# Hybrid layer with gated linear attention, state-space scan and gated feed-forward

A Trainium2 kernel in Tile, and a series of changes to it. Each change is traced through the code, then its result is given.

The kernel normalises 512 sequence rows and 256 context rows, modulates them with `ada` columns, and projects them for four gated linear attention heads and four state-space groups. It then merges both branches through gates and ends with a gated feed-forward part and a final normalisation. Apart from the `ada` blocks, each weight block is loaded into a `raw` tile and split into an F32R high part and a low part, and each product with such a block is three matmuls into PSUM banks of the tags `mm` and `sm`. Long-lived tiles lie in `cst`; start-up tiles lie in `st`, which closes before the pools `pj` and `ch` open. The framework's dependency tracking and the slots of each tag order the engines, while `tc.high_priority()` steers the schedule and `tc.issue_after` adds order edges on one engine.

## The inputs

The reference program's inputs, by name, type and shape:

~~~text
x: float32 [1, 512, 1024]
c: float32 [1, 1024]
ctx: float32 [1, 256, 1024]
c_ctx: float32 [1024]
w_ada: float32 [1, 1024, 6144]
b_ada: float32 [1, 6144]
norm1_w: float32 [1, 1024]
w_in: float32 [1, 1024, 10336]
gla_up_f: float32 [1, 16, 512]
gla_bias_f: float32 [1, 512]
gla_up_b: float32 [1, 16, 512]
gla_bias_b: float32 [1, 512]
gla_norm_w: float32 [1, 256]
conv_w: float32 [1, 4, 3072]
conv_b: float32 [1, 3072]
dt_bias_f: float32 [1, 32]
dt_bias_b: float32 [1, 32]
a_log_f: float32 [1, 32]
a_log_b: float32 [1, 32]
d_skip: float32 [1, 32]
ssm_norm_w: float32 [1, 2048]
w_pa: float32 [1, 1024, 1024]
w_pb: float32 [1, 2048, 1024]
w_out: float32 [1, 1024, 1024]
norm2_w: float32 [1, 1024]
w_gate: float32 [1, 1024, 2816]
w_up: float32 [1, 1024, 2816]
w_down: float32 [1, 2816, 1024]
final_norm_w: float32 [1024]
~~~

## The kernel

This version passes the check below. Parts that the changes do not touch are left out, as marked.

~~~python
from contextlib import ExitStack, nullcontext
import concourse.bass as bass
import concourse.tile as tile
from concourse import mybir
from concourse._compat import with_exitstack
F32 = mybir.dt.float32
F32R = mybir.dt.float32r
I32 = mybir.dt.int32
U8 = mybir.dt.uint8
AF = mybir.ActivationFunctionType
ALU = mybir.AluOpType
P = 128
D = 1024
KD = D // P
SEQ = 512
CTX = 256
NT = SEQ + CTX
NCH = SEQ // P
D_FF = 2816
NFF = D_FF // P
HEADS = 4
DK = 128
DV = 256
GROUPS = 4
HPG = 8
EPS = 1e-6
TAU = 16.0
GRID = 64
C_Q, C_K, C_V, C_R, C_LRF, C_LRB = 0, 512, 1024, 2048, 3072, 3088
C_Z, C_XS, C_BM, C_CM, C_DTF, C_DTB = 3104, 5152, 7200, 7712, 8224, 8256
C_GA, C_GB = 8288, 9312
V_CS, V_BADA, V_N1, V_N2, V_CW, V_CB = 0, 16, 64, 72, 80, 176
V_TOT = 200
R_GN, R_DS, R_DTB, R_AL, R_SN, R_FN, R_N2 = 0, 256, 288, 352, 416, 2464, 3488
R_TOT = 4512
M_ID, M_LE, M_GE, M_GT, M_LT, M_ONE = range(6)
M_TOT = 6
LEVELS = (1, 2, 4, 8, 16, 32, 64)
def weight_plan():
    plan = []
    def blk(key, src, r0, nk, c0, nc):
        plan.append((key, src, r0, nk, c0, nc))
    for b in range(4):
# ... lines 44 to 47 left out
    def some_late(n):
        for _ in range(n):
            if late:
                j = late.pop(0)
                blk(("ada", j), "w_ada", 0, 8, j * P, P)
    def gla(h):
        blk(("q", h), "w_in", 0, 8, C_Q + h * DK, P)
        blk(("k", h), "w_in", 0, 8, C_K + h * DK, P)
        for kh in range(2):
            blk(("v", h, kh), "w_in", kh * 512, 4, C_V + h * DV, DV)
        for kh in range(2):
            blk(("r", h, kh), "w_in", kh * 512, 4, C_R + h * DV, DV)
    def ssd(g):
        blk(("bm", g), "w_in", 0, 8, C_BM + g * P, P)
        blk(("cm", g), "w_in", 0, 8, C_CM + g * P, P)
        for j in range(4):
            blk(("xs", g, j), "w_in", 0, 8, C_XS + g * 512 + j * P, P)
        for c in range(2):
            for kh in range(2):
                blk(("z", g, c, kh), "w_in", kh * 512, 4, C_Z + g * 512 + c * 256, 256)
    def pa(pr):
        for c in range(4):
            blk(("pa", pr, c), "w_pa", pr * 512, 4, c * 256, 256)
    def pb(g):
        for c in range(4):
            blk(("pb", g, c), "w_pb", g * 512, 4, c * 256, 256)
# ... lines 74 to 101 left out
PLAN = weight_plan()
WIDX = {b[0]: i for i, b in enumerate(PLAN)}
WSHAPE = {b[0]: (b[3], b[5]) for b in PLAN}
@with_exitstack
def hybrid_layer_kernel(ctx: ExitStack, tc: tile.TileContext, x, xc, wts, vec, rows, up, msk, lvl, out):
    nc = tc.nc
    PSUM = bass.MemoryType.PSUM
    DRAM = bass.MemoryType.DRAM
    top = ctx.enter_context(tc.tile_pool(name="top", bufs=1, side="right"))
    top.tile([P, 120], F32, name="top_pad")
    cst = ctx.enter_context(tc.tile_pool(name="cst", bufs=1))
    cst.tile([P, 104], F32, name="low_pad")
    wp = ctx.enter_context(tc.tile_pool(name="wp", bufs=2))
    sml = ctx.enter_context(tc.tile_pool(name="sml", bufs=2))
    ps = ctx.enter_context(tc.tile_pool(name="ps", bufs=4, space=PSUM))
    dr = ctx.enter_context(tc.tile_pool(name="dr", bufs=1, space=DRAM))
    def mm_bank(name):
        return ps.tile([P, 512], F32, tag="mm", name=name)
    def sm_bank(name):
        return ps.tile([P, 512], F32, tag="sm", name=name)
    vecs = cst.tile([P, V_TOT], F32, name="vecs")
    nc.scalar.dma_start(vecs, vec)
    mkr = cst.tile([P, 5, P], F32R, name="mkr")
    idt = cst.tile([P, P], F32, name="idt")
    le8 = cst.tile([P, P], U8, name="le8")
    one = cst.tile([P, 1], F32, name="one")
    nc.vector.memset(one, 1.0)
    rsm = cst.tile([P, R_DTB], F32, name="rsm")
    nc.gpsimd.dma_start(rsm, rows[0:1, 0:R_DTB].to_broadcast([P, R_DTB]))
    ident = idt[:, :]
    negh = cst.tile([P, 4], F32, name="negh")
    nc.vector.memset(negh, -0.5)
    def rstd_of(ss, n, name):
        w = ss.shape[1]
        v = sml.tile([P, w], F32, tag="rv", name=f"rv_{name}", bufs=4)
        nc.vector.tensor_scalar(v, ss, 1.0 / n, EPS, ALU.mult, ALU.add)
        r = sml.tile([P, w], F32, tag="rr", name=f"rr_{name}", bufs=4)
        nc.gpsimd.tensor_tensor(r, v, negh[:, 0:w], ALU.pow)
        return r
    def load_raw(key):
        nk, ncol = WSHAPE[key]
        t = wp.tile([P, nk, ncol], F32, tag="raw", name="raw_" + "_".join(map(str, key)), bufs=3)
        nc.sync.dma_start(t, wts[WIDX[key]].rearrange("p (k c) -> p k c", k=nk))
        return t
    split_pool = [False]
    in_start = [False]
    def split_w(key, hi, lo, row=None):
        with nullcontext() if in_start[0] else tc.high_priority():
            raw = load_raw(key)
            if row is not None:
                nc.gpsimd.tensor_tensor(raw[:, 0, :], raw[:, 0, :], row, ALU.mult)
            nc.scalar.activation(hi, raw, AF.Copy)
            (nc.gpsimd if split_pool[0] else nc.vector).tensor_tensor(lo, raw, hi.bitcast(F32), ALU.subtract)
        return hi, lo
    ahead = {}
    def load_w(key, row=None):
        if key in ahead:
            return ahead.pop(key)
        nk, ncol = WSHAPE[key]
        nm = "_".join(map(str, key))
        hi = wp.tile([P, nk, ncol], F32R, tag="whi", name="whi_" + nm)
        lo = wp.tile([P, nk, ncol], F32R, tag="wlo", name="wlo_" + nm)
        return split_w(key, hi, lo, row)
    def mm3(out_, aH, aL, bH, bL, start, stop):
        nc.tensor.matmul(out_, aH, bH, start=start, stop=False)
        nc.tensor.matmul(out_, aH, bL, start=False, stop=False)
        nc.tensor.matmul(out_, aL, bH, start=False, stop=stop)
    cs = cst.tile([P, KD, 2], F32, name="cs")
    ada = cst.tile([P, 48, 2], F32, name="ada")
    nc.vector.memset(ada, 0.0)
    def ada_bias(j, pt, w):
        nc.vector.tensor_tensor(ada[:, j, 0:w], pt[:, 0:w], vecs[:, V_BADA + j:V_BADA + j + 1].to_broadcast([P, w]), ALU.add)
    mix = ExitStack()
    hp = ExitStack()
    hpool = hp.enter_context(tc.tile_pool(name="hp", bufs=1, side="right"))
    hH = hpool.tile([P, KD, NT], F32R, name="hH")
    hL = hpool.tile([P, KD, NT], F32R, name="hL")
    s1 = cst.tile([P, KD, 2], F32, name="s1")
    with tc.tile_pool(name="st", bufs=1) as st:
        tcs = st.tile([P, KD, 2], F32, name="tcs")
# ... lines 182 to 184 left out
        nc.vector.scalar_tensor_tensor(cs, tcs, 1.0, craw, ALU.add, ALU.mult)
        nc.vector.tensor_scalar(cs, cs, 0.5, None, ALU.mult)
        csw = st.tile([P, KD, 32], F32, name="csw")
        nc.gpsimd.memset(csw, 0.0)
        nc.gpsimd.tensor_copy(csw[:, :, 0:2], cs)
        xs_ = [st.tile([P, D], F32, name=f"xt_{i}") for i in range(6)]
        xnT = st.tile([P, KD, NT], F32, name="xnT")
        mk = st.tile([P, M_TOT, P], F32, name="mk")
        def load_aw(b):
            ts = []
            for i in range(2):
                n = WIDX[("ada0", b, 2 * i)]
                raw = st.tile([P, 4, 512], F32, tag="aw", name=f"aw_{b}_{i}", bufs=6)
                nc.sync.dma_start(raw.rearrange("p (j k) c -> p j (k c)", j=2), wts[n:n + 2].rearrange("j p c -> p j c"))
                ts.append(raw)
            return ts
        def load_x(i):
            nc.sync.dma_start(xs_[i], x[i * P:(i + 1) * P, :] if i < 4 else xc[(i - 4) * P:(i - 3) * P, :])
        aw = [None] * 4
        nc.sync.dma_start(mk, msk)
        nc.vector.tensor_copy(idt, mk[:, M_ID, :])
        nc.gpsimd.tensor_copy(mkr, mk[:, 1:6, :])
        nc.gpsimd.tensor_copy(le8, mk[:, M_LE, :])
        sel = st.tile([P, 2], F32, name="sel")
        nc.vector.tensor_tensor(sel, mk[:, M_ID, 0:2], mk[:, M_ID, 32:34], ALU.add)
        for q in (64, 96):
            nc.vector.tensor_tensor(sel, sel, mk[:, M_ID, q:q + 2], ALU.add)
        for i in range(6):
            load_x(i)
        for b in range(4):
            aw[b] = load_aw(b)
        in_start[0] = True
        for key in (("misc",), ("q", 0)):
            ahead[key] = load_w(key)
        in_start[0] = False
        def ada_first(b):
            pt = sm_bank(f"ada_{b}")
            for k in range(KD):
                q = slice(32 * (k % 4), 32 * (k % 4) + 32)
                nc.tensor.matmul(pt[q, :], csw[:, k, :], aw[b][k // 4][:, k % 4, :], start=(k < 4), stop=(k >= 4))
            with tc.high_priority():
                ar = st.tile([P, 512], F32, tag="ar", name=f"ar_{b}", bufs=2)
                nc.scalar.activation(ar, pt, AF.Copy)
                pt = sm_bank(f"adaT_{b}")
                for j in range(4):
                    nc.tensor.matmul(pt[:, 2 * j:2 * j + 2], ar[:, j * P:(j + 1) * P], sel, start=True, stop=True)
                pv = pt[:, 0:8].rearrange("p (c j t) -> p c j t", c=2, t=2)
                k0 = 2 * b
                for c in range(2):
                    j0 = 8 * c + k0
                    nc.vector.tensor_tensor(ada[:, j0:j0 + 2, :], pv[:, c],
                                            vecs[:, V_BADA + j0:V_BADA + j0 + 2].unsqueeze(2).to_broadcast([P, 2, 2]), ALU.add)
                nc.vector.scalar_tensor_tensor(
                    s1[:, k0:k0 + 2, :], ada[:, 8 + k0:10 + k0, :], 1.0,
                    vecs[:, V_N1 + k0:V_N1 + k0 + 2].unsqueeze(2).to_broadcast([P, 2, 2]), ALU.add, ALU.mult)
        def h_of(b):
            for k in (2 * b, 2 * b + 1):
                for w, t0, n in ((0, 0, SEQ), (1, SEQ, CTX)):
                    xv = xnT[:, k, t0:t0 + n]
                    nc.scalar.activation(hH[:, k, t0:t0 + n], xv, AF.Identity, bias=ada[:, k, w:w + 1], scale=s1[:, k, w:w + 1])
                    nc.vector.tensor_scalar(xv, xv, s1[:, k, w:w + 1], ada[:, k, w:w + 1], ALU.mult, ALU.add)
                nc.vector.tensor_tensor(hL[:, k, :], xnT[:, k, :], hH[:, k, :].bitcast(F32), ALU.subtract)
        for i in range(6):
            sq = st.tile([P, D], F32, tag="sq", name=f"xsq_{i}")
            ss = sml.tile([P, 1], F32, tag="ss", name=f"xss_{i}", bufs=4)
            nc.scalar.activation(sq, xs_[i], AF.Square, accum_out=ss)
            r = rstd_of(ss, D, f"x{i}")
            nc.vector.tensor_scalar(xs_[i], xs_[i], r, None, ALU.mult)
            for half in range(2):
                pt = sm_bank(f"xT_{i}_{half}")
# ... lines 255 to 262 left out
    pj = mix.enter_context(tc.tile_pool(name="pj", bufs=2))
    ch = mix.enter_context(tc.tile_pool(name="ch", bufs=1))
    late = list(range(16, 40))
    half_done = []
    loads = [0]
    def some_ada():
        loads[0] += 1
        if loads[0] % 2 == 0 and late:
            return
        if half_done:
            j, pr_ = half_done.pop(0)
            pt = mm_bank(f"ada_{j}")
            nc.tensor.matmul(pt[:, 0:1], pr_, one, start=True, stop=True)
            ada_bias(j, pt, 1)
        if late:
            j = late.pop(0)
            raw = load_raw(("ada", j))
            nc.gpsimd.tensor_tensor(raw, raw, cs[:, :, 0:1].to_broadcast([P, KD, P]), ALU.mult)
            for n in (4, 2):
                nc.gpsimd.tensor_tensor(raw[:, 0:n, :], raw[:, 0:n, :], raw[:, n:2 * n, :], ALU.add)
            pr_ = sml.tile([P, P], F32, tag="apr", name=f"apr_{j}", bufs=1)
            nc.gpsimd.tensor_tensor(pr_, raw[:, 0, :], raw[:, 1, :], ALU.add)
            half_done.append((j, pr_))
    def proj_cols(key, with_ctx):
        if key[0] in ("q", "k") and key[1:2] != (0,):
            for _ in range(2):
                some_ada()
        if key[0] in ("ga", "gb"):
            some_ada()
        hi, lo = load_w(key)
        nm = "_".join(map(str, key))
        lat = mm_bank("l_" + nm)
        cx = mm_bank("c_" + nm) if with_ctx else None
        for k in range(KD):
            st, sp = k == 0, k == KD - 1
            nc.tensor.matmul(lat, hi[:, k, :], hH[:, k, 0:SEQ], start=st, stop=False)
            nc.tensor.matmul(lat, hi[:, k, :], hL[:, k, 0:SEQ], start=False, stop=False)
            if with_ctx:
                nc.tensor.matmul(cx[:, 0:CTX], hi[:, k, :], hH[:, k, SEQ:NT], start=st, stop=False)
                nc.tensor.matmul(cx[:, 0:CTX], hi[:, k, :], hL[:, k, SEQ:NT], start=False, stop=False)
            nc.tensor.matmul(lat, lo[:, k, :], hH[:, k, 0:SEQ], start=False, stop=sp)
            if with_ctx:
                nc.tensor.matmul(cx[:, 0:CTX], lo[:, k, :], hH[:, k, SEQ:NT], start=False, stop=sp)
        return lat, cx
    def proj_rows(keyf, ntile):
        banks = [mm_bank(f"r_{'_'.join(map(str, keyf(0)))}_{b}") for b in range(ntile // 2)]
        for kh in range(2):
            hi, lo = load_w(keyf(kh))
            if keyf(0)[0] in "vr":
                some_ada()
                some_ada()
            for i in range(ntile):
                o = banks[i // 2][:, (i % 2) * 256:(i % 2) * 256 + 256]
                tk = slice(i * P, (i + 1) * P)
                for k in range(4):
                    kk = kh * 4 + k
                    st, sp = kk == 0 and i % 2 == 0, kk == KD - 1 and i % 2 == 1
                    nc.tensor.matmul(o, hH[:, kk, tk], hi[:, k, :], start=st, stop=False, skip_group_check=True)
                    nc.tensor.matmul(o, hH[:, kk, tk], lo[:, k, :], start=False, stop=False, skip_group_check=True)
                    nc.tensor.matmul(o, hL[:, kk, tk], hi[:, k, :], start=False, stop=sp, skip_group_check=True)
        return banks
    lat, cx = proj_cols(("misc",), True)
    M = pj.tile([P, NT], F32, tag="cva", name="M")
    nc.vector.memset(M[0:64, :], 1.0)
    for src, t0, n in ((lat, 0, SEQ), (cx, SEQ, CTX)):
        nc.vector.tensor_copy(M[0:16, t0:t0 + n], src[0:16, 0:n])
        nc.scalar.activation(M[32:48, t0:t0 + n], src[32:48, 0:n], AF.Copy)
        nc.vector.tensor_copy(M[64:128, t0:t0 + n], src[64:128, 0:n])
    early_in = ch.tile([P, 8, 512], F32, tag="y16", name="early_in")
    upr = early_in[0:96, 0:2]
    nc.gpsimd.dma_start(upr, up)
    dtr = early_in[:, 2, 0:P]
    nc.gpsimd.dma_start(dtr, rows[0:1, R_DTB:R_DTB + P].to_broadcast([P, P]))
    U = pj.tile([96, 2, 512], F32R, tag="p4", name="U")
    nc.scalar.activation(U, upr, AF.Copy)
    nc.vector.tensor_tensor(U[32:64], upr[32:64], U[32:64].bitcast(F32), ALU.subtract)
    MS = []
    for d in range(2):
        rs = slice(32 * d, 32 * d + 32)
        m_ = pj.tile([96, NT], F32R, tag="cvt", name=f"MS_{d}")
        nc.vector.tensor_copy(m_[rs], M[rs])
        nc.scalar.activation(m_[32 - 32 * d:64 - 32 * d], M[rs], AF.Copy)
        nc.vector.tensor_tensor(m_[64:96], M[rs], m_[rs].bitcast(F32), ALU.subtract)
        MS.append(m_)
    lvt = cst.tile([P, 7, P], U8, name="lvt")
    lvf = pj.tile([P, 7, P], F32, tag="p4", name="lvf")
    nc.gpsimd.dma_start(lvf, lvl)
    nc.gpsimd.tensor_copy(lvt, lvf)
    gnh = rsm[:, R_GN:R_GN + DV]
    nc.vector.tensor_scalar(gnh, gnh, 0.5, None, ALU.mult)
    def gla_proj_qk(h):
        lat, _ = proj_cols(("q", h), False)
        qT = pj.tile([P, SEQ], F32, tag="p3", name=f"qT_{h}")
        nc.scalar.activation(qT, lat, AF.Copy, scale=float(DK) ** -0.5)
        big = pj.tile([P, 3072], F32, tag="x12", name=f"kv_{h}")
        vt = big[:, 0:1536].rearrange("p (i c) -> p i c", c=DV)
        kt = big[:, 1536:2304].rearrange("p (i c) -> p i c", c=DK)
        kT = big[:, 2304:3072]
        lat, cx = proj_cols(("k", h), True)
        nc.scalar.activation(kT[:, 0:SEQ], lat, AF.Copy)
        nc.vector.tensor_copy(kT[:, SEQ:NT], cx[:, 0:CTX])
        for b, i0, n in ((0, 0, 4), (1, 4, 2)):
            pt = sm_bank(f"kt_{h}_{b}")
# ... lines 366 to 369 left out
    def gla_proj_vr(h, qT, vt, kt, kT):
        banks = proj_rows(lambda kh: ("v", h, kh), 6)
        for b in range(3):
            nc.scalar.activation(vt[:, 2 * b:2 * b + 2, :], banks[b].rearrange("p (i c) -> p i c", c=DV), AF.Copy)
        banks = proj_rows(lambda kh: ("r", h, kh), 4)
        rw = pj.tile([P, 4, DV], F32, tag="p4", name=f"rw_{h}")
        for b in range(2):
            rv = rw[:, 2 * b:2 * b + 2, :]
            pv = banks[b].rearrange("p (i c) -> p i c", c=DV)
            with tc.issue_after((gates_end if h == 0 else ln_end).ins) if h < 2 else nullcontext():
                tanh_end = nc.scalar.activation(rv, pv, AF.Tanh, scale=0.5)
            nc.vector.scalar_tensor_tensor(rv, rv, 1.0, pv, ALU.add, ALU.mult)
            nc.gpsimd.tensor_tensor(rv, rv, gnh.unsqueeze(1).to_broadcast([P, 2, DV]), ALU.mult)
        return (qT, vt, kt, kT, rw), tanh_end
    def gla_proj(h):
        return gla_proj_vr(h, *gla_proj_qk(h))
    gdr = dr.tile([P, 2, 6, 512], F32, name="gdr")
    for d in range(2):
        for i in range(6):
            pt = sm_bank(f"pre_{d}_{i}")
            nc.tensor.matmul(pt, MS[d][:, i * P:(i + 1) * P], U[:, d, :], start=True, stop=True)
            e = ch.tile([P, 512], F32, tag="s2", name=f"ge_{d}_{i}", bufs=7)
            nc.scalar.activation(e, pt, AF.Abs)
            nc.scalar.activation(e, e, AF.Exp, scale=-1.0)
            gates_end = nc.scalar.activation(e, e, AF.Ln, bias=1.0)
            nc.vector.scalar_tensor_tensor(e, pt, 0.0, e, ALU.min, ALU.subtract)
            nc.sync.dma_start(gdr[:, d, i, :], e)
    dsh = [P, 6, 64]
    v = cst.tile(dsh, F32, name="dt_v")
    for b, i0, n in ((0, 0, 4), (1, 4, 2)):
        pt = sm_bank(f"dtT_{b}")
        for i in range(n):
            nc.tensor.transpose(pt[:, i * P:(i + 1) * P], M[:, (i0 + i) * P:(i0 + i + 1) * P], ident)
        nc.vector.tensor_tensor(
            v[:, i0:i0 + n, :], pt[:, 0:n * P].rearrange("p (i c) -> p i c", c=P)[:, :, 64:128],
            dtr[:, 0:64].unsqueeze(1).to_broadcast([P, n, 64]), ALU.add)
    pr, tanh_end = gla_proj(0)
    def mkf(m):
        return mkr[:, m - 1, :].bitcast(F32)
    class Early:
        def __getattr__(self, fn):
            def issue(*args, **kwargs):
                with tc.high_priority():
                    return getattr(nc.tensor, fn)(*args, **kwargs)
            return issue
    early = Early()
    def gla_chain(h, qT, vt, kt, kT, rw, oH, oL):
        def s2(name, shape=(P, SEQ)):
            return ch.tile(list(shape), F32, tag="s2", name=f"{name}_{h}", bufs=7)
        cm, kd = [], []
        for d, mc, ms, n0, far, near in ((0, M_LE, M_GT, 0, 4, 5), (1, M_GE, M_LT, 1, 5, 4)):
            tag = ("cva", "cvt")[d]
            gd = pj.tile([P, 6, DK], F32, tag=tag, name=f"g_{h}_{d}")
            nc.gpsimd.dma_start(gd, gdr[:, d, :, h * DK:(h + 1) * DK])
            pt = sm_bank(f"gc_{h}_{d}")
            for n in range(NCH):
                early.matmul(pt[:, n * P:(n + 1) * P], gd[:, n, :], mkf(mc), start=True, stop=True)
            c_ = s2(f"gcum{d}")
            nc.scalar.activation(c_, pt, AF.Copy, scale=1.0 / TAU)
            cm.append(c_)
            px = sm_bank(f"kx_{h}_{d}")
            early.matmul(px[:, 0:384], mkf(ms), gd[:, n0:n0 + 3, :], start=True, stop=True)
# ... lines 432 to 435 left out
            kk = pj.tile([P, 5, DK], F32, tag=tag, name=f"kd_{h}_{d}")
# ... lines 437 to 439 left out
            nc.vector.tensor_tensor(kk[:, 3:5, :], kk[:, 3:5, :], kt[:, 4:6, :], ALU.mult)
            kd.append(kk)
        qd = []
        tot = sml.tile([P, 2, 4], F32, tag="gtot", name=f"gtot_{h}", bufs=2)
        for d in range(2):
            q_ = s2(f"qd{d}")
            nc.scalar.activation(q_, cm[d], AF.Exp)
            col = P - 1 if d == 0 else 0
            nc.vector.tensor_copy(tot[:, d, :], q_.rearrange("p (n t) -> p n t", t=P)[:, :, col])
            nc.vector.tensor_tensor(q_, q_, qT, ALU.mult)
            qd.append(q_)
        S = [ch.tile([P, 2, DV], F32, tag="z", name=f"S_{h}_{n}", bufs=4) for n in range(NCH)]
        for d, order in ((0, (0, 1, 2, 3)), (1, (3, 2, 1, 0))):
            n0 = 0 if d == 0 else 1
            pt = sm_bank(f"S0_{h}_{d}")
            early.matmul(pt[:, 0:DV], kd[d][:, 3, :], vt[:, 4, :], start=True, stop=False)
# ... lines 456 to 469 left out
        for li, c in enumerate(LEVELS):
            nb = SEQ // (2 * c)
            eq = ch.tile([P, SEQ], F32, tag="E4", name=f"eq_{h}_{c}", bufs=4)
# ... lines 473 to 480 left out
            if c > 1:
                ke = ch.tile([P, SEQ], F32, tag="E4", name=f"ek_{h}_{c}", bufs=4)
# ... lines 483 to 496 left out
        ss = sml.tile([P, NCH], F32, tag="oss", name=f"oss_{h}")
# ... lines 498 to 512 left out
        for n in range(NCH):
# ... lines 514 to 523 left out
            nc.vector.tensor_tensor(oL[dst], pv, oH[dst].bitcast(F32), ALU.subtract)
    def proj_back(keyf, aH, aL, acc, first, done=None):
        for c in range(4):
            hi, lo = load_w(keyf(c))
# ... lines 528 to 544 left out
    def conv_silu(ti, lat, cx, name, dst=None):
        with tc.high_priority():
            n = SEQ if cx is None else NT
            acc = pj.tile([P, NT], F32, tag="cva", name=f"cv_{name}")
# ... lines 549 to 560 left out
            th = pj.tile([P, NT], F32, tag="cvt", name=f"ct_{name}")
# ... lines 562 to 565 left out
    def to_rows(src, dst, name):
        for b, i0, n in ((0, 0, 4), (1, 4, 2)):
            pt = sm_bank(f"tr_{name}_{b}")
            for i in range(n):
                nc.tensor.transpose(pt[:, i * P:(i + 1) * P], src[:, (i0 + i) * P:(i0 + i + 1) * P], ident)
            nc.scalar.activation(dst[:, i0:i0 + n, :], pt[:, 0:n * P].rearrange("p (i c) -> p i c", c=P), AF.Copy)
    def ssd_proj(g):
        bc = pj.tile([P, 2, SEQ], F32, tag="p4", name=f"bc_{g}")
# ... lines 574 to 576 left out
        bt = pj.tile([P, 6, P], F32, tag="p3", name=f"bt_{g}")
# ... lines 578 to 580 left out
        xt = pj.tile([P, 6, 512], F32, tag="x12", name=f"x_{g}")
# ... lines 582 to 585 left out
        z = [ch.tile([P, 512], F32, tag="z", name=f"z_{g}_{i}", bufs=4) for i in range(4)]
# ... lines 587 to 594 left out
    def ssd_chain(g, bc, bt, xt, z, yH, yL):
        hs = slice(g * HPG, (g + 1) * HPG)
        def s2(name, shape=(P, 512)):
            return ch.tile(list(shape), F32, tag="s2", name=f"{name}_{g}", bufs=7)
        v8 = lambda t: t.rearrange("p (e c) -> p e c", c=64)
        b8 = lambda t: t.unsqueeze(2).to_broadcast([P, HPG, 64])
        snw = sml.tile([P, 512], F32, tag="snw", name=f"snw_{g}", bufs=1)
        nc.sync.dma_start(snw, rows[0:1, R_SN + g * 512:R_SN + (g + 1) * 512].to_broadcast([P, 512]))
        nc.vector.tensor_scalar(snw, snw, 0.5, None, ALU.mult)
        def state_in(tiles, d, name):
            pt = sm_bank(f"st_{g}_{name}")
            for i, tl in enumerate(tiles):
                xc_ = s2(f"xc_{name}_{i}")
                (nc.gpsimd if i == 1 else nc.vector).tensor_tensor(v8(xc_), v8(xt[:, tl, :]), b8(coef[:, d, tl, hs]), ALU.mult)
                early.matmul(pt, bt[:, tl, :], xc_, start=(i == 0), stop=(i == len(tiles) - 1))
            return pt
        def step_state(S, n, d, name):
            pt = state_in((n,), d, name)
            Sn = s2(f"S_{name}")
            nc.gpsimd.tensor_tensor(v8(Sn), v8(S), b8(etot[:, n, 32 * d + g * HPG:32 * d + (g + 1) * HPG]), ALU.mult)
            nc.vector.tensor_tensor(Sn, Sn, pt, ALU.add)
            return Sn
# ... lines 617 to 625 left out
        for n in range(NCH):
            tk = slice(n * P, (n + 1) * P)
            EH = HPG // 2
            Eh = []
            for hf in range(2):
                E = []
                hh = slice(g * HPG + hf * EH, g * HPG + (hf + 1) * EH)
                for d in range(2):
                    ed = ch.tile([P, EH, P], F32, tag="E4", name=f"E_{g}_{n}_{hf}_{d}", bufs=4)
# ... lines 635 to 642 left out
            cb = sml.tile([P, P], F32, tag="cb", name=f"cbs_{g}_{n}")
# ... lines 644 to 646 left out
            cbd = sml.tile([P, 1], F32, tag="cbd", name=f"cbd_{g}_{n}")
            nc.vector.scalar_tensor_tensor(pcb[:, P:2 * P], cb, 1.0, ident, ALU.mult, ALU.mult, accum_out=cbd)
            gam = sml.tile([P, HPG], F32, tag="gam", name=f"gam_{g}_{n}")
# ... lines 650 to 667 left out
            ss = sml.tile([P, 1], F32, tag="ss", name=f"yss_{g}_{n}", bufs=4)
# ... lines 669 to 677 left out
    def back_pair(name):
        t = ch.tile([P, 2, 4, SEQ], F32R, tag="h16", name=name)
        return t[:, 0], t[:, 1]
    acc_a = ch.tile([P, 8, SEQ], F32, tag="y16", name="acc_a")
    ydr = dr.tile([P, 8, SEQ], F32, name="ydr")
    tdr = dr.tile([P, 8, 2, SEQ], F32, name="tdr")
    n_early = [0]
    def early_gate():
        j = n_early[0]
        n_early[0] += 1
        for i, key in enumerate(("ga", "gb")):
            lat, _ = proj_cols((key, j), False)
            tg = pj.tile([P, SEQ], F32, tag=("cva", "cvt")[i], name=f"tg_{j}_{i}")
            nc.scalar.activation(tg, lat, AF.Tanh, scale=0.5)
            nc.sync.dma_start(tdr[:, j, i], tg)
# ... lines 693 to 711 left out
    dtb = cst.tile([P, 4, 32], F32, name="dtb")
# ... lines 713 to 723 left out
    def mask_mm(o, m, sl, start=True, stop=True):
        nc.tensor.matmul(o, mkf(m), a[sl], start=start, stop=stop)
# ... lines 726 to 732 left out
    etot = cst.tile([P, 4, 64], F32, name="etot")
# ... lines 734 to 741 left out
    coef = cst.tile([P, 2, 6, 32], F32, name="coef")
# ... lines 743 to 745 left out
    ebias = cst.tile([P, 2, 4, 32], F32, name="ebias")
    for d in range(2):
        nc.vector.tensor_tensor(ebias[:, d], ldt[:, 0:4, 32 * d:32 * d + 32], cum[:, d], ALU.subtract)
    cdr = dr.tile([2, 4, 32, P], F32, name="cdr")
# ... lines 750 to 755 left out
    ecum = cst.tile([P, 2, 4, 32], F32, name="ecum")
# ... lines 757 to 773 left out
    acc_b = ch.tile([P, 8, SEQ], F32, tag="y16", name="acc_b")
# ... lines 775 to 787 left out
    for j in range(n_early[0], 8):
        ya = pj.tile([P, SEQ], F32, tag="cva", name=f"ya_{j}")
        nc.sync.dma_start(ya, ydr[:, j, :])
        lat, _ = proj_cols(("ga", j), False)
        tg = pj.tile([P, 2, SEQ], F32, tag="p4", name=f"tg_{j}")
# ... lines 793 to 801 left out
    adT = ch.tile([96, P], F32, tag="s2", name="adT", bufs=7)
    nc.vector.tensor_copy(adT, pt[0:96, 0:P])
    adr = dr.tile([96, P], F32, name="adr")
    nc.gpsimd.dma_start(adr, adT)
    arow = adr.rearrange("(j t) p -> t j p", t=2)
    g1r = pj.tile([P, D], F32, tag="p4", name="g1r")
    nc.sync.dma_start(g1r.rearrange("p (j c) -> p j c", c=P), arow[0:1, 16:24, :].to_broadcast([P, 8, P]))
    def half_rows(name, j0):
        ts = []
        for c in range(2):
            t = ch.tile([P, 512], F32, tag="s2", name=f"{name}_{c}", bufs=7)
            nc.sync.dma_start(t.rearrange("p (j c) -> p j c", c=P), arow[0:1, j0 + 4 * c:j0 + 4 * c + 4, :].to_broadcast([P, 4, P]))
            ts.append(t)
        return ts
    sh2 = half_rows("sh2", 24)
    sc2 = half_rows("sc2", 32)
    for c in range(2):
        n2 = ch.tile([P, 512], F32, tag="s2", name=f"n2_{c}", bufs=7)
# ... lines 820 to 822 left out
    f2 = ctx.enter_context(tc.tile_pool(name="f2", bufs=1, side="right"))
    hres = [f2.tile([P, D], F32, name=f"hres_{i}") for i in range(4)]
    for i in range(4):
        nc.sync.dma_start(hres[i], x[i * P:(i + 1) * P, :])
    mt = pj.tile([P, 3072], F32R, tag="x12", name="mt_0")
    mt2 = pj.tile([P, 3072], F32R, tag="x12", name="mt_1")
    mH = [mt[:, 512 * i:512 * (i + 1)] for i in range(6)] + [mt2[:, 512 * i:512 * (i + 1)] for i in range(2)]
    mL = [mt2[:, 512 * (i + 2):512 * (i + 3)] for i in range(4)]
    mL += [pj.tile([P, SEQ], F32R, tag="p3", name=f"mL_{i}") for i in range(2)]
    mL += [pj.tile([P, SEQ], F32R, tag="cvt", name=f"mLb_{i}") for i in range(2)]
    def merge(j):
        ta, tb = (ch.tile([P, SEQ], F32, tag="E4", name=f"tgm_{j}_{i}", bufs=4) for i in range(2))
        nc.sync.dma_start(ta, tdr[:, j, 0])
        nc.sync.dma_start(tb, tdr[:, j, 1])
        if j < n_early[0]:
            ya = ch.tile([P, SEQ], F32, tag="E4", name=f"yam_{j}", bufs=4)
            nc.sync.dma_start(ya, ydr[:, j, :])
            nc.vector.scalar_tensor_tensor(ta, ta, 1.0, ya, ALU.add, ALU.mult)
        nc.vector.scalar_tensor_tensor(tb, tb, 1.0, acc_b[:, j, :], ALU.add, ALU.mult)
        nc.gpsimd.tensor_tensor(ta, ta, tb, ALU.add)
        nc.scalar.activation(mH[j], ta, AF.Copy, scale=0.5)
        nc.vector.scalar_tensor_tensor(mL[j], ta, 0.5, mH[j].bitcast(F32), ALU.mult, ALU.subtract)
    proj_back(lambda c: ("pb", 3, c), *yy, acc_b, False, done=merge)
    ob = [[(sm_bank if i < 2 else mm_bank)(f"ob_{i}_{c}") for c in range(2)] for i in range(4)]
    def rows_mm(bank, aH, aL, k, i, hi, lo, c, last):
        tk = slice(i * P, (i + 1) * P)
        cl = slice(c * 512, (c + 1) * 512)
        mm3(bank[i][c], aH[k][:, tk], aL[k][:, tk], hi[:, cl], lo[:, cl], k == 0, k == last)
    for k in range(4):
        hi, lo = load_w(("out", k), g1r)
        for i in range(4):
            for c in range(2):
                rows_mm(ob, mH, mL, k, i, hi[:, 0], lo[:, 0], c, 7)
    ow = [load_w(("out", k), g1r) for k in (4, 5)]
    w67 = ch.tile([P, 4, 1024], F32R, tag="h16", name="w67")
    for n, k in enumerate((6, 7)):
        ow.append(split_w(("out", k), w67[:, 2 * n:2 * n + 1, :], w67[:, 2 * n + 1:2 * n + 2, :], g1r))
    h2H = f2.tile([P, KD, SEQ], F32R, tag="hH", name="h2H")
    h2L = f2.tile([P, KD, SEQ], F32R, tag="hL", name="h2L")
    for i in range(4):
# ... lines 863 to 865 left out
        sq = sml.tile([P, 2], F32, tag="sq2", name=f"hss_{i}")
        for c in range(2):
            cl = slice(c * 512, (c + 1) * 512)
            nc.vector.tensor_tensor(hres[i][:, cl], hres[i][:, cl], ob[i][c], ALU.add)
            o = ch.tile([P, 512], F32, tag="z", name=f"o_{i}_{c}", bufs=4)
            nc.scalar.activation(o, hres[i][:, cl], AF.Square, accum_out=sq[:, c:c + 1])
        ss = sml.tile([P, 1], F32, tag="ss", name=f"hs_{i}", bufs=4)
        with tc.high_priority():
            nc.vector.tensor_tensor(ss, sq[:, 0:1], sq[:, 1:2], ALU.add)
            r = rstd_of(ss, D, f"h{i}")
        for half in range(2):
            xn = ch.tile([P, 512], F32, tag="z", name=f"hn_{i}_{half}", bufs=4)
            nc.vector.scalar_tensor_tensor(xn, hres[i][:, half * 512:(half + 1) * 512], r, sc2[half], ALU.mult, ALU.mult)
            (nc.gpsimd if (i, half) == (2, 1) else nc.vector).tensor_tensor(xn, xn, sh2[half], ALU.add)
            pt = sm_bank(f"hT_{i}_{half}")
            for k in range(4):
                nc.tensor.transpose(pt[:, k * P:(k + 1) * P], xn[:, k * P:(k + 1) * P], ident)
            dst = (slice(None), slice(half * 4, half * 4 + 4), slice(i * P, (i + 1) * P))
            pv = pt.rearrange("p (k t) -> p k t", t=P)
            nc.scalar.activation(h2H[dst], pv, AF.Copy)
            nc.vector.tensor_tensor(h2L[dst], pv, h2H[dst].bitcast(F32), ALU.subtract)
    tc.keep_in_program_order(nc.scalar.preload_act_table_set("silu_and_others"))
    yw = ch.tile([P, 4, KD, P], F32R, tag="y16", name="w_up")
    split_pool[0] = True
    for j in range(2):
        ahead[("gate", j)] = load_w(("gate", j))
        ahead[("up", j)] = split_w(("up", j), yw[:, 2 * j], yw[:, 2 * j + 1])
    split_pool[0] = False
    mix.close()
    fp = ctx.enter_context(tc.tile_pool(name="fp", bufs=1))
    fH = fp.tile([P, NFF, SEQ], F32R, name="fH")
    fL = fp.tile([P, NFF, SEQ], F32R, name="fL")
    late += range(40, 48)
    fnr = fp.tile([P, D], F32, name="fnr")
    nc.sync.dma_start(fnr, rows[0:1, R_FN:R_FN + D].to_broadcast([P, D]))
    for j0, nj in [(0, 2)] + [(j, 1) for j in range(2, NFF)]:
        js = range(j0, j0 + nj)
        ws = {(key, j): load_w((key, j)) for j in js for key in ("gate", "up")}
        if j0 >= 2:
            some_ada()
        pts = {(key, j): mm_bank(f"{key}_{j}") for j in js for key in ("gate", "up")}
        for t0, n in (((0, 256), (256, 256)) if nj == 2 else ((0, 512),)):
            tk = slice(t0, t0 + n)
            for kj, (hi, lo) in ws.items():
                for k in range(KD):
                    nc.tensor.matmul(pts[kj][:, tk], hi[:, k, :], h2H[:, k, tk], start=(k == 0), stop=False)
                    nc.tensor.matmul(pts[kj][:, tk], hi[:, k, :], h2L[:, k, tk], start=False, stop=False)
                    nc.tensor.matmul(pts[kj][:, tk], lo[:, k, :], h2H[:, k, tk], start=False, stop=(k == KD - 1))
        for j in js:
            if nj == 2:
                f = sml.tile([P, SEQ], F32, tag="snw", name=f"f_{j}", bufs=1)
            else:
                f = fp.tile([P, SEQ], F32, tag="f32", name=f"f_{j}", bufs=2)
# ... lines 919 to 921 left out
            nc.vector.tensor_tensor(fL[:, j, :], f, fH[:, j, :].bitcast(F32), ALU.subtract)
    ob = [[(sm_bank if i < 2 else mm_bank)(f"db_{i}_{c}") for c in range(2)] for i in range(4)]
    while late or half_done:
        some_ada()
    pt = sm_bank("adaT2")
    nc.tensor.transpose(pt[0:16, 0:P], ada[:, 40:48, :].rearrange("p j t -> p (j t)"), ident)
    adT2 = fp.tile([16, P], F32, name="adT2")
    nc.vector.tensor_copy(adT2, pt[0:16, 0:P])
    adr2 = dr.tile([16, P], F32, name="adr2")
    nc.gpsimd.dma_start(adr2, adT2)
    g2r = fp.tile([P, D], F32, name="g2r")
    nc.sync.dma_start(g2r.rearrange("p (j c) -> p j c", c=P),
                      adr2.rearrange("(j t) p -> t j p", t=2)[0:1].to_broadcast([P, 8, P]))
    fHk = [fH[:, k, :] for k in range(NFF)]
    fLk = [fL[:, k, :] for k in range(NFF)]
    K0 = NFF - 6
    for k in range(K0):
        hi, lo = load_w(("down", k))
        for i in range(4):
            for c in range(2):
                rows_mm(ob, fHk, fLk, k, i, hi[:, 0], lo[:, 0], c, K0 - 1 if (i, c) == (3, 1) else NFF - 1)
    dw = [load_w(("down", k)) for k in (K0, K0 + 1)]
    we = [f2.tile([P, 4, 1024], F32R, tag=t, name="w" + t) for t in ("hH", "hL")]
    for n in range(4):
        dw.append(split_w(("down", K0 + 2 + n), we[0][:, n:n + 1, :], we[1][:, n:n + 1, :]))
    for i in range(4):
        last = i == 3
        pieces = [(0, 512), (512, 256), (768, 256)] if last else [(0, 512), (512, 512)]
        sq = sml.tile([P, len(pieces)], F32, tag=f"sq{len(pieces)}", name=f"fss_{i}")
        tk = slice(i * P, (i + 1) * P)
        def add_gated(acc, c0, w, name):
            o = fp.tile([P, 512], F32, tag="f32", name=name, bufs=2)[:, 0:w]
            nc.vector.tensor_tensor(o, acc, g2r[:, c0:c0 + w], ALU.mult)
            nc.vector.tensor_tensor(hres[i][:, c0:c0 + w], hres[i][:, c0:c0 + w], o, ALU.add)
            return o
        if last:
            add_gated(ob[3][1], 512, 512, "fo_part")
        for n_, (c0, w) in enumerate(pieces):
            acc = ob[i][c0 // 512][:, c0 % 512:c0 % 512 + w]
            fresh = n_ > 0 and last
            if fresh:
                acc = sm_bank(f"db_last_{n_}")[:, 0:w]
# ... lines 964 to 972 left out
        ss = sml.tile([P, 1], F32, tag="ss", name=f"fs_{i}", bufs=4)
# ... lines 974 to 977 left out
        for c in range(2):
            cl = slice(c * 512, (c + 1) * 512)
            o = fp.tile([P, 512], F32, tag="fo", name=f"fin_{i}_{c}", bufs=2)
# ... lines 981 to 1031 left out
def kernel(**inputs):
# ... lines 1033 to 1037 left out
    for name, arr in lay_out(inputs).items():
        arrays[f"in_{name}_dram"] = arr
        args.append(nc.dram_tensor(f"in_{name}_dram", arr.shape, mybir.dt.from_np(arr.dtype), kind="ExternalInput").ap())
    args.append(nc.dram_tensor("out_0_dram", (SEQ, D), F32, kind="ExternalOutput").ap())
# ... lines 1042 to 1046 left out
~~~

## The check

Each version is built for the chip and then run in the instruction-level simulator with its race detector on. The run must end, and the outputs must be finite and agree with the reference within bounds. A version can fail by a data race (a PSUM bank conflict among them), a semaphore race, a deadlock, NaN or inf, wrong values, a read of memory that it has not written, or a refusal by the build. The simulator fills memory that was never written with NaN and refuses most reads of bytes that still belong to an earlier tile. Tile gives a tile its slot at its first write; tiles of one tag take their slots in the order in which the code first writes them, while other ready work may be reordered; a deadlock over slots is found when the kernel is built.

## Change 1, to the kernel above

~~~diff
--- before.py
+++ after.py
@@ -308,7 +308,7 @@
         banks = [mm_bank(f"r_{'_'.join(map(str, keyf(0)))}_{b}") for b in range(ntile // 2)]
         for kh in range(2):
             hi, lo = load_w(keyf(kh))
-            if keyf(0)[0] in "vr":
+            if keyf(0)[0] in "vr" and keyf(0)[:2] != ("v", 0):
                 some_ada()
                 some_ada()
             for i in range(ntile):
~~~

The change stops `proj_rows` from calling `some_ada` while it projects the `v` blocks of head 0, so those pieces of the `ada` work move to later calls. Two things are to be checked: whether the remaining calls empty `late` and `half_done` before `ada` is transposed into `adT`, and whether the new order of `raw` and `apr` tiles lets each get its slot without a circular wait.

`late` starts as `list(range(16, 40))`, 24 entries. While it holds any, `if loads[0] % 2 == 0 and late:` returns on even calls, so calls 1, 3, up to 47 pop one entry each. Call 48 finds `late` empty, passes that line and finishes the entry left in `half_done`. With `HEADS = 4`, heads 1 to 3 give 12 calls from `q` and `k` and 12 from `v`, the four heads give 16 from `r`, and the eight `ga` projections give 8. That is 48, with the `gb` calls on top, so both lists are empty before the transpose.

Four calls went away, an even number, so each pair of calls still holds one that works. In head 0 the `raw` order becomes both `v` halves, `r` half 0, `ada` 16, `r` half 1, `ada` 17. A working call issues the matmul that reads the waiting `pr_` before it writes the next `apr` tile. That matmul needs one `mm` bank of four, while `v` keeps three and `r` two. Every wait therefore points to earlier code.

Verdict: it passes the check.

Result: the version passed the check.

## Change 2, on top of change 1

~~~diff
--- before.py
+++ after.py
@@ -148,6 +148,8 @@
     def split_w(key, hi, lo, row=None):
         with nullcontext() if in_start[0] else tc.high_priority():
             raw = load_raw(key)
+            if callable(hi):
+                hi, lo = hi(), lo()
             if row is not None:
                 nc.gpsimd.tensor_tensor(raw[:, 0, :], raw[:, 0, :], row, ALU.mult)
             nc.scalar.activation(hi, raw, AF.Copy)
@@ -216,18 +218,21 @@
         in_start[0] = True
         for key in (("misc",), ("q", 0)):
             ahead[key] = load_w(key)
+        kw = st.tile([P, 2, KD, P], F32R, name="kw")
+        ahead[("k", 0)] = split_w(("k", 0), kw[:, 0], kw[:, 1])
         in_start[0] = False
+        ada_end = [None]
         def ada_first(b):
             pt = sm_bank(f"ada_{b}")
             for k in range(KD):
                 q = slice(32 * (k % 4), 32 * (k % 4) + 32)
                 nc.tensor.matmul(pt[q, :], csw[:, k, :], aw[b][k // 4][:, k % 4, :], start=(k < 4), stop=(k >= 4))
             with tc.high_priority():
-                ar = st.tile([P, 512], F32, tag="ar", name=f"ar_{b}", bufs=2)
+                ar = st.tile([P, 512], F32, tag="ar", name=f"ar_{b}", bufs=1)
                 nc.scalar.activation(ar, pt, AF.Copy)
                 pt = sm_bank(f"adaT_{b}")
                 for j in range(4):
-                    nc.tensor.matmul(pt[:, 2 * j:2 * j + 2], ar[:, j * P:(j + 1) * P], sel, start=True, stop=True)
+                    ada_end[0] = nc.tensor.matmul(pt[:, 2 * j:2 * j + 2], ar[:, j * P:(j + 1) * P], sel, start=True, stop=True)
                 pv = pt[:, 0:8].rearrange("p (c j t) -> p c j t", c=2, t=2)
                 k0 = 2 * b
                 for c in range(2):
@@ -283,6 +288,7 @@
             pr_ = sml.tile([P, P], F32, tag="apr", name=f"apr_{j}", bufs=1)
             nc.gpsimd.tensor_tensor(pr_, raw[:, 0, :], raw[:, 1, :], ALU.add)
             half_done.append((j, pr_))
+    early_cx = []
     def proj_cols(key, with_ctx):
         if key[0] in ("q", "k") and key[1:2] != (0,):
             for _ in range(2):
@@ -292,17 +298,28 @@
         hi, lo = load_w(key)
         nm = "_".join(map(str, key))
         lat = mm_bank("l_" + nm)
-        cx = mm_bank("c_" + nm) if with_ctx else None
-        for k in range(KD):
-            st, sp = k == 0, k == KD - 1
-            nc.tensor.matmul(lat, hi[:, k, :], hH[:, k, 0:SEQ], start=st, stop=False)
-            nc.tensor.matmul(lat, hi[:, k, :], hL[:, k, 0:SEQ], start=False, stop=False)
-            if with_ctx:
-                nc.tensor.matmul(cx[:, 0:CTX], hi[:, k, :], hH[:, k, SEQ:NT], start=st, stop=False)
-                nc.tensor.matmul(cx[:, 0:CTX], hi[:, k, :], hL[:, k, SEQ:NT], start=False, stop=False)
-            nc.tensor.matmul(lat, lo[:, k, :], hH[:, k, 0:SEQ], start=False, stop=sp)
-            if with_ctx:
-                nc.tensor.matmul(cx[:, 0:CTX], lo[:, k, :], hH[:, k, SEQ:NT], start=False, stop=sp)
+        joined = key == ("k", 0)
+        if joined:
+            cx = early_cx[0][:, CTX:2 * CTX]
+        else:
+            cx = mm_bank("c_" + nm) if with_ctx else None
+        if key == ("misc",):
+            early_cx.append(cx)
+        first = key in (("q", 0), ("k", 0))
+        with ExitStack() as late_part:
+            for k in range(KD):
+                st, sp = k == 0, k == KD - 1
+                if first and k == 4:
+                    late_part.enter_context(tc.issue_after(ada_end[0].ins))
+                nc.tensor.matmul(lat, hi[:, k, :], hH[:, k, 0:SEQ], start=st, stop=False)
+                nc.tensor.matmul(lat, hi[:, k, :], hL[:, k, 0:SEQ], start=False, stop=False)
+                if with_ctx:
+                    nc.tensor.matmul(cx[:, 0:CTX], hi[:, k, :], hH[:, k, SEQ:NT], start=st and not joined, stop=False,
+                                     skip_group_check=True)
+                    nc.tensor.matmul(cx[:, 0:CTX], hi[:, k, :], hL[:, k, SEQ:NT], start=False, stop=False, skip_group_check=True)
+                nc.tensor.matmul(lat, lo[:, k, :], hH[:, k, 0:SEQ], start=False, stop=sp)
+                if with_ctx:
+                    nc.tensor.matmul(cx[:, 0:CTX], lo[:, k, :], hH[:, k, SEQ:NT], start=False, stop=sp, skip_group_check=True)
         return lat, cx
     def proj_rows(keyf, ntile):
         banks = [mm_bank(f"r_{'_'.join(map(str, keyf(0)))}_{b}") for b in range(ntile // 2)]
@@ -395,7 +412,7 @@
             nc.vector.scalar_tensor_tensor(e, pt, 0.0, e, ALU.min, ALU.subtract)
             nc.sync.dma_start(gdr[:, d, i, :], e)
     dsh = [P, 6, 64]
-    v = cst.tile(dsh, F32, name="dt_v")
+    v = early_in[:, 2, P:512].rearrange("p (i h) -> p i h", i=6)
     for b, i0, n in ((0, 0, 4), (1, 4, 2)):
         pt = sm_bank(f"dtT_{b}")
         for i in range(n):
~~~

The change splits the `("k", 0)` weights early into `kw`, gives their context product the second half of the `misc` bank, delays some matmuls, makes `ar` single-buffered and puts `v` inside `early_in`. Two things are to be checked: whether `kw` keeps its bytes until the last `("k", 0)` matmul although `st` closes earlier, and whether the `misc` start matmul precedes every joined write to that bank.

`kw` is a tile of `st`, whose `with` block ends before `pj` is opened, so `pj` is laid over the space that `st` gives back. A first write in `pj` waits for the release of `st`'s tiles, and `kw` is released after the last `("k", 0)` matmul. Its bytes are kept, at the price of that wait.

The joined product passes `start=st and not joined`, which is false, into columns 256 to 511 of the `misc` bank. The copies into `M` read columns 0 to 255 of it after the `misc` matmuls. Accesses to one bank of a tile are serialised in code order, so the joined matmuls follow those copies and hence the start matmul.

The two orders close a circle. `M` lies in `pj` and waits for `kw`; `kw` waits for the joined matmuls; these wait for the copies into `M`. All four `mm` slots stay taken: `l_misc` and `c_misc` by those copies, `l_q_0` by `qT`, `l_k_0` by `kT`, both also in `pj`. The `v` banks get no slot, and scheduling stops.

Verdict: it deadlocks.

Result: the version deadlocked.

~~~text
DeadlockException: Deadlock detected!
Tile snw_1_5529 (needed by I-5530, InstDMACopy from kernel.py::619) is waiting for a slot of tag 'snw' of pool 'sml' (bufs=1); all of that tag's slots are held by snw_0_4403.
Tile whi_r_0_0_840 (needed by I-844, InstActivation from kernel.py::155) is waiting for a slot of tag 'whi' of pool 'wp' (bufs=2); all of that tag's slots are held by whi_v_0_0_679, whi_v_0_1_757.
Tile r_v_0_0_0_676 (needed by I-685, InstMatmult from kernel.py::337) is waiting for a slot of tag 'mm' of pool 'ps' (bufs=4); all of that tag's slots are held by c_misc_404, l_k_0_615, l_misc_403, l_q_0_587.
Tile raw_ada_18_1265 (needed by I-1266, InstDMACopy from kernel.py::144) is waiting for a slot of tag 'raw' of pool 'wp' (bufs=3); all of that tag's slots are held by raw_ada_17_910, raw_r_0_0_842, raw_r_0_1_903.
[cut]
~~~

## Change 3, to the kernel above

~~~diff
--- before.py
+++ after.py
@@ -895,7 +895,8 @@
     fp = ctx.enter_context(tc.tile_pool(name="fp", bufs=1))
     fH = fp.tile([P, NFF, SEQ], F32R, name="fH")
     fL = fp.tile([P, NFF, SEQ], F32R, name="fL")
-    late += range(40, 48)
+    g2r = fp.tile([P, D], F32, name="g2r")
+    nc.sync.dma_start(g2r.rearrange("p (j c) -> p j c", c=P), arow[0:1, 40:48, :].to_broadcast([P, 8, P]))
     fnr = fp.tile([P, D], F32, name="fnr")
     nc.sync.dma_start(fnr, rows[0:1, R_FN:R_FN + D].to_broadcast([P, D]))
     for j0, nj in [(0, 2)] + [(j, 1) for j in range(2, NFF)]:
~~~

The change drops the queuing of `ada` columns 40 to 47 in `late` and adds an early load of `g2r` from `arow`, leaving the later `adr2` path in place. Two things are to be checked: whether `ada[:, 40:48]` holds the projected values whenever it is copied out for `g2r`, and whether the two tiles named `g2r` can follow each other in the single-buffered pool `fp`.

`ada` starts from `nc.vector.memset(ada, 0.0)`. `ada_first` fills two columns from each `j0 = 8 * c + k0`, with `c` 0 or 1 and `k0` 0, 2, 4 or 6, which makes columns 0 to 15. `some_ada` fills the columns that `late` names, and `late` starts as `list(range(16, 40))`. The removed line `late += range(40, 48)` was what queued 40 to 47. Those columns keep their zeros, without projection or bias, both when `adT` feeds `arow` and when `nc.tensor.transpose(pt[0:16, 0:P], ada[:, 40:48, :]` runs.

The two `g2r` tiles share one slot of `fp`. The first is touched only by its DMA, because the name is bound again before `add_gated` reads it. It is released when that DMA is done, and the second then takes the slot, so nothing waits in a circle.

`add_gated` computes `o` as `acc` times `g2r`, which is zero everywhere, and adds it to `hres`. The whole feed-forward contribution is lost; the rows are finite and initialised, but they are not the layer's output.

Verdict: it gives wrong values.

Result: the version gave wrong values.

~~~text
output 0 (1, 512, 1024): relative error 9.283e-01 (under 2e-2 is asked for); farthest at (0, 367, 490): 1.3290393352508545 for 26.539209365844727
~~~

## Change 4, on top of change 1

~~~diff
--- before.py
+++ after.py
@@ -148,6 +148,8 @@
     def split_w(key, hi, lo, row=None):
         with nullcontext() if in_start[0] else tc.high_priority():
             raw = load_raw(key)
+            if callable(hi):
+                hi, lo = hi(), lo()
             if row is not None:
                 nc.gpsimd.tensor_tensor(raw[:, 0, :], raw[:, 0, :], row, ALU.mult)
             nc.scalar.activation(hi, raw, AF.Copy)
@@ -216,7 +218,9 @@
         in_start[0] = True
         for key in (("misc",), ("q", 0)):
             ahead[key] = load_w(key)
+        ahead[("k", 0)] = split_w(("k", 0), *[lambda n=n: wp.tile([P, KD, P], F32R, tag="raw", name=f"k_{n}", bufs=3) for n in ("hi", "lo")])
         in_start[0] = False
+        ada_end = [None]
         def ada_first(b):
             pt = sm_bank(f"ada_{b}")
             for k in range(KD):
@@ -227,7 +231,7 @@
                 nc.scalar.activation(ar, pt, AF.Copy)
                 pt = sm_bank(f"adaT_{b}")
                 for j in range(4):
-                    nc.tensor.matmul(pt[:, 2 * j:2 * j + 2], ar[:, j * P:(j + 1) * P], sel, start=True, stop=True)
+                    ada_end[0] = nc.tensor.matmul(pt[:, 2 * j:2 * j + 2], ar[:, j * P:(j + 1) * P], sel, start=True, stop=True)
                 pv = pt[:, 0:8].rearrange("p (c j t) -> p c j t", c=2, t=2)
                 k0 = 2 * b
                 for c in range(2):
@@ -283,6 +287,7 @@
             pr_ = sml.tile([P, P], F32, tag="apr", name=f"apr_{j}", bufs=1)
             nc.gpsimd.tensor_tensor(pr_, raw[:, 0, :], raw[:, 1, :], ALU.add)
             half_done.append((j, pr_))
+    early_cx, misc_start = [], []
     def proj_cols(key, with_ctx):
         if key[0] in ("q", "k") and key[1:2] != (0,):
             for _ in range(2):
@@ -292,17 +297,32 @@
         hi, lo = load_w(key)
         nm = "_".join(map(str, key))
         lat = mm_bank("l_" + nm)
-        cx = mm_bank("c_" + nm) if with_ctx else None
-        for k in range(KD):
-            st, sp = k == 0, k == KD - 1
-            nc.tensor.matmul(lat, hi[:, k, :], hH[:, k, 0:SEQ], start=st, stop=False)
-            nc.tensor.matmul(lat, hi[:, k, :], hL[:, k, 0:SEQ], start=False, stop=False)
-            if with_ctx:
-                nc.tensor.matmul(cx[:, 0:CTX], hi[:, k, :], hH[:, k, SEQ:NT], start=st, stop=False)
-                nc.tensor.matmul(cx[:, 0:CTX], hi[:, k, :], hL[:, k, SEQ:NT], start=False, stop=False)
-            nc.tensor.matmul(lat, lo[:, k, :], hH[:, k, 0:SEQ], start=False, stop=sp)
-            if with_ctx:
-                nc.tensor.matmul(cx[:, 0:CTX], lo[:, k, :], hH[:, k, SEQ:NT], start=False, stop=sp)
+        joined = key == ("k", 0)
+        if joined:
+            cx = early_cx[0][:, CTX:2 * CTX]
+        else:
+            cx = mm_bank("c_" + nm) if with_ctx else None
+        if key == ("misc",):
+            early_cx.append(cx)
+        first = key in (("q", 0), ("k", 0))
+        with ExitStack() as late_part:
+            for k in range(KD):
+                st, sp = k == 0, k == KD - 1
+                if joined and k == 0:
+                    late_part.enter_context(tc.issue_after(misc_start[0].ins))
+                if first and k == 4:
+                    late_part.enter_context(tc.issue_after(ada_end[0].ins))
+                nc.tensor.matmul(lat, hi[:, k, :], hH[:, k, 0:SEQ], start=st, stop=False)
+                nc.tensor.matmul(lat, hi[:, k, :], hL[:, k, 0:SEQ], start=False, stop=False)
+                if with_ctx:
+                    m_ = nc.tensor.matmul(cx[:, 0:CTX], hi[:, k, :], hH[:, k, SEQ:NT], start=st and not joined, stop=False,
+                                          skip_group_check=True)
+                    if key == ("misc",) and k == 0:
+                        misc_start.append(m_)
+                    nc.tensor.matmul(cx[:, 0:CTX], hi[:, k, :], hL[:, k, SEQ:NT], start=False, stop=False, skip_group_check=True)
+                nc.tensor.matmul(lat, lo[:, k, :], hH[:, k, 0:SEQ], start=False, stop=sp)
+                if with_ctx:
+                    nc.tensor.matmul(cx[:, 0:CTX], lo[:, k, :], hH[:, k, SEQ:NT], start=False, stop=sp, skip_group_check=True)
         return lat, cx
     def proj_rows(keyf, ntile):
         banks = [mm_bank(f"r_{'_'.join(map(str, keyf(0)))}_{b}") for b in range(ntile // 2)]
~~~

The change splits the `("k", 0)` weights early into two `raw` slots, puts their context product in the second half of the `misc` bank and orders matmuls with `issue_after`. Two things are to be checked: whether every later `load_raw` can wait for the slots of `k_hi` and `k_lo` without a cycle, and whether the `misc` start matmul clears the bank before any joined write.

The tag `raw` has three slots, first written in the order `misc`, `q` 0, `k` 0, `k_hi`, `k_lo`. `k_hi` takes the slot of the `misc` block and `k_lo` that of the `q` block; both are freed by their splits into the two free pairs of `whi` and `wlo`. The `k` block's own slot is freed by the subtraction that writes `k_lo`, and later `load_raw` calls pass through it one at a time. `k_hi` and `k_lo` are held until the `("k", 0)` matmuls end. Those need `hH`, `hL`, `ada_end`, the copies into `M` and the fourth `mm` slot, after `l_misc`, `c_misc` and `l_q_0`. None of these needs a later `raw` tile, so no cycle arises.

`tc.issue_after(misc_start[0].ins)` is entered at `k == 0`, before any joined matmul is traced. Matmuls start and complete in program order (the Trainium skill, "TensorE: Matmul & The Clock Gate"), so the clear comes first. The start clears the 2 KiB bank; `misc` sets bits in columns 0 to 255, and the joined product, with start false, first overwrites columns 256 to 511 and then accumulates.

Verdict: it passes the check.

Result: the version passed the check.

## Change 5, on top of change 4

~~~diff
--- before.py
+++ after.py
@@ -227,7 +227,7 @@
                 q = slice(32 * (k % 4), 32 * (k % 4) + 32)
                 nc.tensor.matmul(pt[q, :], csw[:, k, :], aw[b][k // 4][:, k % 4, :], start=(k < 4), stop=(k >= 4))
             with tc.high_priority():
-                ar = st.tile([P, 512], F32, tag="ar", name=f"ar_{b}", bufs=2)
+                ar = st.tile([P, 512], F32, tag="ar", name=f"ar_{b}", bufs=1)
                 nc.scalar.activation(ar, pt, AF.Copy)
                 pt = sm_bank(f"adaT_{b}")
                 for j in range(4):
~~~

The change reduces the `ar` tiles, which `ada_first` copies out of PSUM, from two buffers to one. Two things are to be checked: whether all four `adaT` matmuls of one block have read `ar` before the next block's copy overwrites it, and whether that wait, together with `tc.high_priority()` and the `issue_after` on `ada_end`, leaves an order of instructions without a cycle.

With `bufs=1` the next block's `ar` gets the slot only when the current one is released, and a release depends on every accessor of the tile. The accessors are one `nc.scalar.activation(ar, pt, AF.Copy)` and the four matmuls of `for j in range(4)`, which read `ar[:, j * P:(j + 1) * P]`. The next copy therefore starts after all four reads.

Those four matmuls need `ar`, `sel` and one `sm` bank. Within a call the `ada` bank is written first and the `adaT` bank second, and tiles of one tag are first written in code order. So the `adaT` bank has its slot before the next block's `ada` bank can take one and wait for `ar`. `tc.high_priority()` ranks ready instructions and adds no wait.

`ada_end` is the last of these matmuls. `issue_after` puts the matmuls of `("q", 0)` and `("k", 0)` with `k` from 4 to 7 behind it, while it reads `ar` and `sel` and nothing that they write. The waits all point to earlier blocks, so an order exists.

Verdict: it passes the check.

Result: the version passed the check.

## Change 6, on top of change 4

~~~diff
--- before.py
+++ after.py
@@ -148,8 +148,6 @@
     def split_w(key, hi, lo, row=None):
         with nullcontext() if in_start[0] else tc.high_priority():
             raw = load_raw(key)
-            if callable(hi):
-                hi, lo = hi(), lo()
             if row is not None:
                 nc.gpsimd.tensor_tensor(raw[:, 0, :], raw[:, 0, :], row, ALU.mult)
             nc.scalar.activation(hi, raw, AF.Copy)
@@ -218,7 +216,8 @@
         in_start[0] = True
         for key in (("misc",), ("q", 0)):
             ahead[key] = load_w(key)
-        ahead[("k", 0)] = split_w(("k", 0), *[lambda n=n: wp.tile([P, KD, P], F32R, tag="raw", name=f"k_{n}", bufs=3) for n in ("hi", "lo")])
+        kw = st.tile([P, 2, KD, P], F32R, name="kw")
+        ahead[("k", 0)] = split_w(("k", 0), kw[:, 0], kw[:, 1])
         in_start[0] = False
         ada_end = [None]
         def ada_first(b):
@@ -227,7 +226,7 @@
                 q = slice(32 * (k % 4), 32 * (k % 4) + 32)
                 nc.tensor.matmul(pt[q, :], csw[:, k, :], aw[b][k // 4][:, k % 4, :], start=(k < 4), stop=(k >= 4))
             with tc.high_priority():
-                ar = st.tile([P, 512], F32, tag="ar", name=f"ar_{b}", bufs=2)
+                ar = st.tile([P, 512], F32, tag="ar", name=f"ar_{b}", bufs=1)
                 nc.scalar.activation(ar, pt, AF.Copy)
                 pt = sm_bank(f"adaT_{b}")
                 for j in range(4):
@@ -287,7 +286,7 @@
             pr_ = sml.tile([P, P], F32, tag="apr", name=f"apr_{j}", bufs=1)
             nc.gpsimd.tensor_tensor(pr_, raw[:, 0, :], raw[:, 1, :], ALU.add)
             half_done.append((j, pr_))
-    early_cx, misc_start = [], []
+    early_cx = []
     def proj_cols(key, with_ctx):
         if key[0] in ("q", "k") and key[1:2] != (0,):
             for _ in range(2):
@@ -308,17 +307,13 @@
         with ExitStack() as late_part:
             for k in range(KD):
                 st, sp = k == 0, k == KD - 1
-                if joined and k == 0:
-                    late_part.enter_context(tc.issue_after(misc_start[0].ins))
                 if first and k == 4:
                     late_part.enter_context(tc.issue_after(ada_end[0].ins))
                 nc.tensor.matmul(lat, hi[:, k, :], hH[:, k, 0:SEQ], start=st, stop=False)
                 nc.tensor.matmul(lat, hi[:, k, :], hL[:, k, 0:SEQ], start=False, stop=False)
                 if with_ctx:
-                    m_ = nc.tensor.matmul(cx[:, 0:CTX], hi[:, k, :], hH[:, k, SEQ:NT], start=st and not joined, stop=False,
-                                          skip_group_check=True)
-                    if key == ("misc",) and k == 0:
-                        misc_start.append(m_)
+                    nc.tensor.matmul(cx[:, 0:CTX], hi[:, k, :], hH[:, k, SEQ:NT], start=st and not joined, stop=False,
+                                     skip_group_check=True)
                     nc.tensor.matmul(cx[:, 0:CTX], hi[:, k, :], hL[:, k, SEQ:NT], start=False, stop=False, skip_group_check=True)
                 nc.tensor.matmul(lat, lo[:, k, :], hH[:, k, 0:SEQ], start=False, stop=sp)
                 if with_ctx:
@@ -415,7 +410,7 @@
             nc.vector.scalar_tensor_tensor(e, pt, 0.0, e, ALU.min, ALU.subtract)
             nc.sync.dma_start(gdr[:, d, i, :], e)
     dsh = [P, 6, 64]
-    v = cst.tile(dsh, F32, name="dt_v")
+    v = early_in[:, 2, P:512].rearrange("p (i h) -> p i h", i=6)
     for b, i0, n in ((0, 0, 4), (1, 4, 2)):
         pt = sm_bank(f"dtT_{b}")
         for i in range(n):
~~~

The change moves the early `("k", 0)` weights from `raw` slots to `kw` in `st`, drops the `misc_start` edge, makes `ar` single-buffered and puts `v` inside `early_in`. Two things are to be checked: whether the `misc` start matmul still precedes every joined write to its bank, and whether `kw` keeps its bytes until the last `("k", 0)` matmul although `st` closes earlier.

The `misc` matmul at `k == 0` starts the bank; the joined product passes `start=st and not joined`, which is false. Between them stand the copies into `M`, which read columns 0 to 255 of the bank after the `misc` matmuls. A TensorE write against a read of the same bank is a collision (the Trainium skill, "PSUM — Partial Sum Buffer"), and same-bank accesses of a tile are serialised in code order. The joined matmuls follow the copies, so the start still precedes them without the edge.

`kw` lies in `st`, and `pj` is opened after `st` has ended, over its space. First writes in `pj` wait for the release of `kw`, which comes after the last `("k", 0)` matmul, so its bytes are kept.

`M` is in `pj`, however. It waits for `kw`, `kw` for the joined matmuls, and these for the copies into `M`. Of four `mm` slots, `l_misc` and `c_misc` await those copies, and `l_q_0` and `l_k_0` await `qT` and `kT`, also in `pj`. The `v` banks find none free, so the `v` weights keep both `whi` slots and nothing can proceed.

Verdict: it deadlocks.

Result: the version deadlocked.

~~~text
DeadlockException: Deadlock detected!
Tile snw_1_5529 (needed by I-5530, InstDMACopy from kernel.py::617) is waiting for a slot of tag 'snw' of pool 'sml' (bufs=1); all of that tag's slots are held by snw_0_4403.
Tile whi_r_0_0_840 (needed by I-844, InstActivation from kernel.py::153) is waiting for a slot of tag 'whi' of pool 'wp' (bufs=2); all of that tag's slots are held by whi_v_0_0_679, whi_v_0_1_757.
Tile r_v_0_0_0_676 (needed by I-685, InstMatmult from kernel.py::335) is waiting for a slot of tag 'mm' of pool 'ps' (bufs=4); all of that tag's slots are held by c_misc_404, l_k_0_615, l_misc_403, l_q_0_587.
Tile raw_ada_18_1265 (needed by I-1266, InstDMACopy from kernel.py::144) is waiting for a slot of tag 'raw' of pool 'wp' (bufs=3); all of that tag's slots are held by raw_ada_17_910, raw_r_0_0_842, raw_r_0_1_903.
[cut]
~~~
